# A change to a kernel

A Trainium2 kernel in raw Bass. Each change is traced through the code before it is run; then its result is given, and at the end why.

## The inputs

From the reference program:

~~~python
D_MODEL = 1024
BATCH = 1
SEQ = 256
DEPTH = 1
MLSTM_HEADS = 4
MLSTM_WIDTH = D_MODEL
MLSTM_HEAD_DIM = MLSTM_WIDTH // MLSTM_HEADS
MLSTM_CHUNK = 64
CONV_WIDTH = 4
ATTN_PATTERNS = ((128, 1), (512, 4), (2048, 16))
ATTN_GROUP_HEADS = 4
ATTN_HEAD_DIM = 128
ATTN_HEADS = ATTN_GROUP_HEADS * len(ATTN_PATTERNS)
ATTN_WIDTH = ATTN_HEADS * ATTN_HEAD_DIM
ATTN_OUT_WIDTH = ATTN_GROUP_HEADS * ATTN_HEAD_DIM
ATTN_BLOCK = 128
ALIBI_MAX_BIAS = 8.0
N_EXPERTS = 16
N_EXPERT_GROUPS = 4
EXPERTS_PER_GROUP = N_EXPERTS // N_EXPERT_GROUPS
TOP_K = 2
D_FF_EXPERT = 512
IN_SPLITS = (MLSTM_WIDTH, MLSTM_WIDTH, MLSTM_WIDTH, MLSTM_WIDTH, 2 * MLSTM_HEADS,
             ATTN_WIDTH, ATTN_WIDTH, ATTN_WIDTH, D_MODEL, D_MODEL)
IN_COLS = sum(IN_SPLITS)
EPS = 1e-6
kernel_name = "hybrid_mlstm_dilated_alibi_moe_block"
_drawn_inputs = setup_inputs
def setup_inputs(seed: int = 0) -> dict:
    key = jax.random.key(seed)
    ks = jax.random.split(key, 24)
    nrm = lambda k, shape, s: jax.random.normal(k, shape, jnp.float32) * s
    D, H = D_MODEL, MLSTM_HEADS
    i_b = nrm(ks[5], (DEPTH, H), 0.1)
    f_b = jnp.linspace(3.0, 6.0, H, dtype=jnp.float32)[None, :] + nrm(ks[6], (DEPTH, H), 0.1)
    return {
        "x": nrm(ks[0], (BATCH, SEQ, D), 1.0),
        "c": nrm(ks[1], (BATCH, D), 1.0),
        "ada_w": nrm(ks[2], (DEPTH, D, 6 * D), 0.5 * D ** -0.5),
        "ada_b": nrm(ks[3], (DEPTH, 6 * D), 0.02),
        "w_in": nrm(ks[4], (DEPTH, D, IN_COLS), D ** -0.5),
        "mlstm_conv": nrm(ks[7], (DEPTH, CONV_WIDTH, 2 * MLSTM_WIDTH), CONV_WIDTH ** -0.5),
        "mlstm_gate_b": jnp.concatenate([i_b, f_b], axis=-1),
        "mlstm_norm_g": 1.0 + nrm(ks[8], (DEPTH, MLSTM_WIDTH), 0.02),
        "w_branch_m": nrm(ks[9], (DEPTH, MLSTM_WIDTH, D), MLSTM_WIDTH ** -0.5),
        "w_branch_a": nrm(ks[10], (DEPTH, ATTN_OUT_WIDTH, D), ATTN_OUT_WIDTH ** -0.5),
        "w_out": nrm(ks[11], (DEPTH, D, D), D ** -0.5),
        "router_w": nrm(ks[12], (D, N_EXPERTS), D ** -0.5),
        "router_b": nrm(ks[13], (N_EXPERTS,), 0.01),
        "w_gate_e": nrm(ks[14], (DEPTH, N_EXPERTS, D, D_FF_EXPERT), D ** -0.5),
        "w_up_e": nrm(ks[15], (DEPTH, N_EXPERTS, D, D_FF_EXPERT), D ** -0.5),
        "w_down_e": nrm(ks[16], (DEPTH, N_EXPERTS, D_FF_EXPERT, D), D_FF_EXPERT ** -0.5),
        "norm_mix_g": 1.0 + nrm(ks[17], (DEPTH, D), 0.02),
        "norm_ffn_g": 1.0 + nrm(ks[18], (DEPTH, D), 0.02),
        "final_norm_g": 1.0 + nrm(ks[19], (D,), 0.02),
    }
def setup_inputs(seed=0):
    import zlib
    import numpy as np
    out = dict(_drawn_inputs(seed))
    spreads = {}
    factors = {'mlstm_norm_g': 8.0, 'norm_mix_g': 5.663, 'norm_ffn_g': 2.811, 'final_norm_g': 2.838}
    for name, (base, spread) in spreads.items():
        noise = np.random.default_rng([zlib.crc32(name.encode()), seed]).standard_normal(out[name].shape)
        drawn = base * np.exp(spread * noise) if base else spread * noise
        out[name] = __import__('jax').numpy.asarray(drawn.astype(out[name].dtype))
    for name, factor in factors.items():
        out[name] = (out[name] * factor).astype(out[name].dtype)
    return out
~~~

## The kernel

This version passes the check below. Parts that the changes do not touch are left out, as marked.

~~~python
import math
from contextlib import ExitStack
import concourse.bass as bass
from concourse import mybir
ALU = mybir.AluOpType
ACT = mybir.ActivationFunctionType
F32 = mybir.dt.float32
F32R = mybir.dt.float32r
I32 = mybir.dt.int32
AX_X = mybir.AxisListType.X
P = 128
D = 1024
KT = D // P
T = 256
TT = T // P
NB = 512
KB = 4
EPS = 1e-6
NEG = -1e30
MH, MD = 4, 256
AH, AD, AG = 12, 128, 3
AM = AH // AG
PATTERNS = ((128, 1), (512, 4), (2048, 16))
NE, FF = 16, 512
GROUPS, PER = 4, 4
SLOTS = 64
VISITS = T // SLOTS
RAW, RING = 4, 3
IF_AT = 4 * D
IF_N = 2 * MH
IN_GROUPS = (
# ... lines 32 to 40 left out
GROUP_LIST = IN_GROUPS + [("bm", 0, True), ("bm", NB, True), ("ba", 0, True), ("ba", NB, True),
                          ("wo", 0, False), ("wo", NB, False)]
EARLY = 3
BLOCKS = [(_g, _h * KB, _h == 0, _h == 1) for _h in range(2) for _g in range(EARLY)]
# ... lines 45 to 48 left out
LAST_BLOCK = {g: b for b, (g, _, _, end) in enumerate(BLOCKS) if end}
NBLK = len(BLOCKS)
BLK_IN = 2 * len(IN_GROUPS)
AHEAD = RING - 1
CONV_AT = {3: (0, 0), 4: (0, 1), 5: (1, 0), 6: (1, 1), 7: (2, 0), 8: (3, 0), 9: (3, 1), 10: (2, 1)}
# ... lines 54 to 80 left out
RSLOTS = 19
CHUNKS = 2 * PAIRS * 6
def near(start, kk, k):
    return slice(start + kk // k * k * P + kk % k, start + (kk // k + 1) * k * P, k)
def nearby(row):
    return row.rearrange("q (h p k) -> q h k p", p=P, k=KB)
def dealt(row):
    return row.rearrange("q (h k p) -> q h k p", p=P, k=KB)
PARTS = [(matrix, half) for matrix in ("gate", "up", "down") for half in range(2)]
NPART = len(PARTS)
def build(nc, A, out):
    with ExitStack() as ctx:
        base = (nc.sbuf_base + 63) // 64 * 64
        ctx.enter_context(nc.sbuf_tensor("arena", [P, (nc.sbuf_usable_end - base) // 4 - 32], F32))
        K = 1024
# ... lines 96 to 106 left out
        def sem(name):
            return ctx.enter_context(nc.semaphore(name))
        raw = [at(f"raw{i}", 8 * i, [P, KB, NB]) for i in range(RAW)]
        hi = [at(f"hi{i}", 32 + 8 * i, [P, KB, NB], F32R) for i in range(RING)]
        lo = [at(f"lo{i}", 56 + 8 * i, [P, KB, NB], F32R) for i in range(RING)]
# ... lines 112 to 135 left out
        x_res = at("x_res", 164, [P, TT, D])
        mod = at("mod", 172, [P, 4, D])
# ... lines 138 to 143 left out
        scratch = at("scratch", 136, [P, TT, NB])
        x_res_t = [at("x_res_t0", 188, [P, KB, T]), at("x_res_t1", 156, [P, KB, T])]
        rt = at("rt", 160, [P, 16, TT, NE])
        squares = at("squares", 162, [P, NB])
        xg_hi = at("xg_hi", 120, [P, TT, D], F32R)
        xg_lo = at("xg_lo", 128, [P, TT, D], F32R)
        xe_t = at("xe_t", 156, [P, KT, 4 * SLOTS])
        onehot = at("onehot", 136, [P, TT, 4 * SLOTS], F32R)
# ... lines 152 to 165 left out
        ident = small("ident", [P, P])
        ones = small("ones", [P, P])
# ... lines 168 to 175 left out
        slot_tab = at("slot_tab", tables_at, [P, TT, VISITS * NE + 2])
        comb_tab = at("comb_tab", tables_at + 544 / K, [P, TT, VISITS * NE + 2])
        slot_off = at("slot_off", tables_at + 1088 / K, [P, VISITS, NE])
        rw_scaled = at("rw_scaled", tables_at + 1344 / K, [P, KT, NE])
        shift_part = at("shift_part", tables_at + 1344 / K + 512 / K, [P, KT, NE])
        slot_id = bias_a[:, 0:SLOTS]
        tri_lt = bias_a[:, 128:256]
# ... lines 183 to 190 left out
        st = small("st", [P, 40])
# ... lines 192 to 202 left out
        logit_shift = small("logit_shift", [P, NE])
# ... lines 204 to 206 left out
        many = small("many", [P, 2])
        many_i = small("many_i", [P, 2], I32)
        ps = [ctx.enter_context(nc.psum_tensor(f"ps{i}", [P, 512], F32)) for i in range(8)]
# ... lines 210 to 215 left out
        hi_ready, lo_ready, block_done = sem("hi_ready"), sem("lo_ready"), sem("block_done")
        evac_act, evac_dve = sem("evac_act"), sem("evac_dve")
        consts_ready, acc_zero, ones_column = sem("consts_ready"), sem("acc_zero"), sem("ones_column")
        pick_zero, pick_ready = sem("pick_zero"), sem("pick_ready")
        pool_step, act_step, dve_step = sem("pool_step"), sem("act_step"), sem("dve_step")
        pe_side, act_side, dve_side = sem("pe_side"), sem("act_side"), sem("dve_side")
        qk_ready = sem("qk_ready")
        x_again, fin_loaded = sem("x_again"), sem("fin_loaded")
        ring_loaded = [sem(f"ring_loaded{i}") for i in range(RSLOTS)]
# ... lines 225 to 230 stand in the diff
            "sg_ready", "he_ready", "he_turned", "he_t_ready", "y_out", "y_hi_ready", "y_split"))
        moe_done, squared, last_var, last_sqrt, last_rms, out_early, out_act, out_dve, stored = (sem(n) for n in (
            "moe_done", "squared", "last_var", "last_sqrt", "last_rms", "out_early", "out_act", "out_dve", "stored"))
        order = {"pe": [], "act": [], "dve": []}
        def plan():
# ... lines 236 to 242 left out
            for s in range(NBLK):
# ... lines 244 to 300 left out
                if s == LAST_BLOCK[25]:
# ... lines 302 to 310 stand in the diff
        made = {"pe": 0, "act": 0, "dve": 0}
        def after(eng, *events):
            for e in events:
                engine, count = where[e]
                eng.wait_ge(side_sem[engine], count)
        def event(ins, name):
            engine, count = where[name]
            made[engine] += 1
            assert made[engine] == count, (name, made[engine], count)
            ins.then_inc(side_sem[engine], 1)
        def stepper(eng, s):
            count = [0]
            def step(ins):
                count[0] += 1
                ins.then_inc(s, 1)
                eng.wait_ge(s, count[0])
# ... lines 327 to 333 left out
        def evacuated(eng, g):
            e = evac_engine(g)
            groups = [x for x in range(len(GROUP_LIST)) if evac_engine(x) == e]
            if e == "dve":
                groups = conv_order + groups[len(conv_order):]
            eng.wait_ge(evac_dve if e == "dve" else evac_act, groups.index(g) + 1)
# ... lines 340 to 354 left out
        def block_source(item):
# ... lines 356 to 359 left out
            g, k0, _, _ = BLOCKS[n]
            name, c, _ = GROUP_LIST[g]
            w = {"bm": "w_branch_m", "ba": "w_branch_a", "wo": "w_out"}.get(name, "w_in")
# ... lines 363 to 368 stand in the diff
        def _(sp):
            sp.dma_start(cs[:], A["c"].rearrange("b (p k) -> (b p) k", k=KT)).then_inc(c_loaded, 16)
            sp.dma_start(x_in[:], A["x"][0].rearrange("(t p) n -> p t n", p=P)).then_inc(x_loaded, 16)
            matrices = {"gate": A["w_gate_e"][0], "up": A["w_up_e"][0], "down": A["w_down_e"][0]}
            def load(slot, p, part, e):
                matrix, half = PARTS[part]
# ... lines 375 to 413 left out
            for n in range(4, RSLOTS):
# ... lines 415 to 424 left out
                if n in (11, 12):
                    used_up(sp, ("w", NBLK - 13 + n))
# ... lines 427 to 433 stand in the diff
                load_chunk(n)
# ... lines 435 to 462 left out
        def _(pool):
# ... lines 464 to 486 left out
            pool.dma_start(gate_b[:], A["mlstm_gate_b"][0:1, :].broadcast_to([P, IF_N])).then_inc(small_loaded, 16)
# ... lines 488 to 494 stand in the diff
        @block.scalar
        def _(act):
            A_ = nc.scalar.activation
            step = stepper(act, act_step)
            def split_hi(b):
                src = raw_here(act, ("w", b))
                if b >= RING:
                    act.wait_ge(block_done, b - RING + 1)
                nc.scalar.copy(hi[b % RING][:], src[:]).then_inc(hi_ready, 1)
# ... lines 504 to 549 left out
# ... lines 550 to 557 stand in the diff
                    act.wait_ge(small_loaded, 64)
                    event(nc.scalar.copy(wif[:, :, 0:IF_N], w_if[:]), "wif_hi")
                if s in CONV_AT:
                    gq, half = CONV_AT[s]
                    act.wait_ge(block_done, LAST_BLOCK[gq] + 1)
# ... lines 563 to 663 left out
                if s in (LAST_BLOCK[23], LAST_BLOCK[24]):
                    j = s - LAST_BLOCK[23]
                    half = slice(KB * j, KB * (j + 1))
                    after(act, f"y_f32_{j}", "ffn_col")
# ... lines 668 to 675 stand in the diff
                    for t in range(TT):
# ... lines 677 to 703 stand in the diff
            def turn_out(n):
                act.wait_ge(he_turned, n + 1)
                nc.scalar.copy(he_t[:], ps[6][:].rearrange("p (k s) -> p k s", k=FF // P)).then_inc(he_t_ready, 1)
# ... lines 707 to 723 left out
            def last_norm():
# ... lines 725 to 734 left out
# ... lines 735 to 743 stand in the diff
                gate_silu(p)
                turn_out(p)
                if p % 2 and p < PAIRS - 1:
                    for kb in (0, 2):
                        act.wait_ge(gathered, 4 * (p // 2 + 1) + kb + 1)
# ... lines 749 to 770 left out
# ... lines 771 to 784 stand in the diff
# ... lines 785 to 804 left out
                V.scalar_tensor_tensor(out=dst, in0=src[:].rearrange("p k n -> p (k n)"), scalar=cs[:, k:k + 1], in1=dst,
                                       op0=ALU.mult, op1=ALU.add).then_inc(ada_done, 1)
            def inv_rms(ss, var, name):
                event(V.tensor_scalar(var, ss, 1.0 / D, EPS, ALU.mult, ALU.add), name)
            after(dve, "x_ss")
            inv_rms(st[:, 0:2], st[:, 2:4], "x_var")
# ... lines 811 to 816 stand in the diff
                    cols = slice(n * T, (n + 1) * T)
# ... lines 818 to 848 left out
# ... lines 849 to 855 stand in the diff
# ... lines 856 to 886 left out
                if end and kind == "ba":
                    j = col // NB
                    for n, bank in enumerate(banks):
                        view = sig_ga[:, 4 * j + 2 * n:4 * j + 2 * n + 2, :]
                        ins = V.tensor_tensor(view, ps[bank][:].rearrange("p (c t) -> p c t", c=2), view, ALU.mult)
                    ins.then_inc(evac_dve, 1)
# ... lines 893 to 901 stand in the diff
# ... lines 902 to 906 left out
                        for t in range(TT):
                            view = x_res[:, t, col:col + NB]
                            ins = V.tensor_tensor(view, view, scratch[:, t, :], ALU.add)
# ... lines 910 to 933 stand in the diff
                    dve.wait_ge(consts_ready, 4)
# ... lines 935 to 1039 left out
                if s == FFN_COL_AT[1]:
# ... lines 1041 to 1048 left out
                    event(V.tensor_reduce(logit_shift[:], shift_part[:].rearrange("p k n -> p n k"), AX_X, ALU.add), "shift_sum")
# ... lines 1050 to 1100 stand in the diff
            for t in range(TT):
# ... lines 1102 to 1116 stand in the diff
                        onehot[:, t, :].rearrange("p (e s) -> p e s", e=4),
# ... lines 1118 to 1128 stand in the diff
                    ins.then_inc(y_out, 1)
            def split_y(h):
                cols = slice(h * NB, (h + 1) * NB)
                V.tensor_tensor(y_lo_e[:, cols], y_e[:, cols], y_hi_e[:, cols].bitcast(F32), ALU.subtract).then_inc(y_split, 1)
# ... lines 1133 to 1141 left out
            def split_weights(parts, src, count):
# ... lines 1143 to 1162 stand in the diff
                    gate_y()
# ... lines 1164 to 1223 left out
        def _(pe):
# ... lines 1225 to 1260 left out
            def logits(t, h):
                for k in range(KB):
                    ins = mm(ps[4][:, t * NE:(t + 1) * NE], x_res_t[h][:, k, t * P:(t + 1) * P], rw_scaled[:, KB * h + k, :],
                             start=(t == 0 and h == 0 and k == 0), stop=(h == 1 and k == KB - 1), skip_group_check=True)
                return ins
            for s, (g, k0, first, end) in enumerate(BLOCKS):
# ... lines 1267 to 1289 left out
                elif channel_major:
                    for c in range(4):
# ... lines 1292 to 1301 left out
                        for k in range(KB):
                            if s == EARLY - 1 and c == 3 and k == 2:
                                mod_columns(1, 7)
                            for n, (w, x) in enumerate(((w_hi, x_hi), (w_hi, x_lo), (w_lo, x_hi))):
                                ins = mm(dst, w[:, k, cols], x[:, k0 + k, :],
                                         start=(first and c % 2 == 0 and k == 0 and n == 0),
                                         stop=(end and k == KB - 1 and n == 2), skip_group_check=True)
# ... lines 1309 to 1323 stand in the diff
                            logits(0, 0)
# ... lines 1325 to 1445 left out
                if s == LAST_BLOCK[25] + 1:
                    after(pe, "x1_0", "mod0")
                    for t in range(TT):
                        for k in range(KB):
# ... lines 1450 to 1484 stand in the diff
                    for part in parts:
                        x = (xg_hi, xg_lo)[part]
                        for t in range(TT):
                            ins = mm(dst, x[:, t, kk * P:(kk + 1) * P], onehot[:, t, 0:cols],
                                     start=(part == 0 and kk % 2 == 0 and t == 0), stop=(part == 1 and t == TT - 1),
# ... lines 1490 to 1497 stand in the diff
                        ins = mm(ps[bank][64 * s:64 * s + 64, :], xe_t[:, kk, col + s * SLOTS:col + (s + 1) * SLOTS], w[:, k, :],
                                 start=(kk == 0), stop=(kk == KT - 1))
                        if k == KB - 1:
                            ins.then_inc(chunk_used, 1)
# ... lines 1502 to 1536 left out
            def group_slots(g):
                slots = [(2 * g + e) % RSLOTS for e in range(2)]
# ... lines 1539 to 1560 stand in the diff
                pe.wait_ge(y_out, 2 * p)
# ... lines 1562 to 1568 left out
                if p:
# ... lines 1570 to 1579 stand in the diff
# ... lines 1580 to 1582 left out
                    pe.wait_ge(xe_act, 2 * q + 1)
# ... lines 1584 to 1657 left out
~~~

## The check

Each version is built for the chip and then run in the instruction-level simulator with its race detector on. The run must end, and the outputs must be finite and agree with the reference within bounds. A version can fail by a data race, a semaphore race, a deadlock, NaN or inf, wrong values, a read of memory that it has not written, or a refusal by the build. The simulator fills memory that was never written with NaN and refuses most reads of bytes that still belong to an earlier tile.

## Change 1, to the kernel above

~~~diff
--- before.py
+++ after.py
@@ -225,6 +225,7 @@
         last_loaded = [sem(f"last_loaded{e}") for e in range(2)]
         chunk_used = sem("chunk_used")
         xg_split, weights_high, weights_split = sem("xg_split"), sem("weights_high"), sem("weights_split")
+        xe_early = sem("xe_early")
         onehot_ready, slots_turned, gathered, xe_act, xe_dve, scat_ready, scattered = (sem(n) for n in (
             "onehot_ready", "slots_turned", "gathered", "xe_act", "xe_dve", "scat_ready", "scattered"))
         sg_ready, he_ready, he_turned, he_t_ready, y_out, y_hi_ready, y_split = (sem(n) for n in (
@@ -302,9 +303,11 @@
                     dve += ["x1_0"]; act.append("x1_ss0")
                 if s == LAST_BLOCK[25] + 1:
                     pe.append("x1_turn0"); act.append("x1_turned0")
-            pe += ["wo_t0", "x1_turn1_t0", "x1_turn1_t1", "logits", "bcast3", "rank_sums"]
-            act += ["x1_ss1_t0", "x1_turned1_t0", "x1_ss1_t1", "x1_turned1_t1", "x1_sqrt", "scores", "xg_hi0", "xg_hi1", "mod3"]
-            dve += ["x1_1_t0", "x1_1_t1", "x1_var", "x1_rms", "logits_all", "picked", "ranks", "many"]
+            pe += ["wo_t0", "wo_t1_0", "x1_turn1_t0", "logits0", "x1_turn1_t1", "logits1", "bcast3", "rank_sums"]
+            act += ["x1_ss1_t0", "x1_turned1_t0", "x1_sqrt0", "x1_ss1_t1_0", "x1_ss1_t1_1", "x1_turned1_t1", "x1_sqrt1", "scores",
+                    "xg_hi0_0", "xg_hi1_0", "mod3", "xg_hi0_1", "xg_hi1_1"]
+            dve += ["x1_1_t0", "x1_var0", "x1_rms0", "x1_1_t1_0", "x1_1_t1_1", "logits_all0", "x1_copied1_t1", "x1_var1", "x1_rms1",
+                    "logits_all1", "picked", "rank0", "ranks", "comb", "many"]
         plan()
         side_sem = {"pe": pe_side, "act": act_side, "dve": dve_side}
         where = {n: (e, i + 1) for e, names in order.items() for i, n in enumerate(names)}
@@ -363,6 +366,8 @@
             return A[w][0].rearrange("(k p) n -> p k n", p=P)[:, k0:k0 + KB, c:c + NB]
         def hm_bank(h, k):
             return ps[(0, 1, 4, 5)[2 * h + k // 2]][:, (k % 2) * T:(k % 2 + 1) * T]
+        def last_bank(h):
+            return (ps[3], ps[6])[h][:, 0:T]
         m_i, m_f, m_abs, m_lf, m_cum, m_ng, m_g, m_floor, m_den, m_ss, m_rec, m_tmp = range(12)
         block = ctx.enter_context(nc.Block())
         @block.sync
@@ -427,7 +432,7 @@
                 if n in (13, 15, 17):
                     sp.wait_ge(block_done, NBLK - 2 + (n - 13) // 2)
                 load_chunk(n)
-            after(sp, "logits")
+            after(sp, "logits1")
             sp.dma_start(fin_g[:], A["final_norm_g"].rearrange("(a n) -> a n", a=1).broadcast_to([P, D])).then_inc(fin_loaded, 16)
             for n in range(RSLOTS, CHUNKS - 4):
                 sp.wait_ge(chunk_used, n - RSLOTS + 1)
@@ -488,7 +493,7 @@
             pool.dma_start(rw[:].rearrange("p (h k) n -> p h (k n)", h=2), A["router_w"].rearrange("(h p k) n -> p h (k n)", h=2, p=P)).then_inc(small_loaded, 16)
             pool.dma_start(rb[:], A["router_b"].rearrange("(a n) -> a n", a=1).broadcast_to([P, NE])).then_inc(small_loaded, 16)
             after(pool, "a_prob3")
-            nc.gpsimd.iota(slot_id, pattern=[[1, SLOTS]], base=0, channel_multiplier=0,
+            nc.gpsimd.iota(slot_id, pattern=[[1, SLOTS]], base=1, channel_multiplier=0,
                            allow_small_or_imprecise_dtypes=True).then_inc(consts_ready, 1)
             nc.gpsimd.affine_select(out=tri_lt, in_=ones[:], compare_op=ALU.is_ge, fill=0.0, base=-1,
                                     pattern=[[1, P]], channel_multiplier=-1).then_inc(consts_ready, 1)
@@ -550,8 +555,10 @@
             split_first(0)
             split_hi(1)
             for s in range(NBLK):
-                if s + AHEAD < NBLK and s + AHEAD != EARLY:
+                if s + AHEAD < NBLK and s + AHEAD != EARLY and s != LAST_BLOCK[24]:
                     split_hi(s + AHEAD)
+                if s == LAST_BLOCK[23]:
+                    split_hi(LAST_BLOCK[24] + AHEAD)
                 if s == 1:
                     split_first(1)
                 if s == WIF_AT:
@@ -668,8 +675,8 @@
                     event(nc.scalar.copy(y_hi[:, half, :], sig_gm[:, half, :]), f"y_hi{j}")
                 if s == LAST_BLOCK[25]:
                     after(act, "x1_0")
-                    step(A_(squares[:], x_res[:, 0, 0:NB], ACT.Square, accum_out=st[:, 8:9]))
-                    event(A_(squares[:], x_res[:, 1, 0:NB], ACT.Square, accum_out=st[:, 9:10]), "x1_ss0")
+                    step(A_(squares[:], x_res[:, 0, 0:NB], ACT.Square, scale=1.0 / 32.0, accum_out=st[:, 8:9]))
+                    event(A_(squares[:], x_res[:, 1, 0:NB], ACT.Square, scale=1.0 / 32.0, accum_out=st[:, 9:10]), "x1_ss0")
                     A_(st[:, 30:31], st[:, 2:3], ACT.Sqrt)
                 if s == LAST_BLOCK[25] + 1:
                     after(act, "x1_turn0")
@@ -677,27 +684,40 @@
                         ins = nc.scalar.copy(x_res_t[0][:, :, t * P:(t + 1) * P],
                                              ps[4 + t][:].rearrange("p (c t) -> p c t", c=KB))
                     event(ins, "x1_turned0")
-            for t in range(TT):
-                after(act, f"x1_1_t{t}", *(("x1_ss0",) if t == 0 else ("x1_ss1_t0",)))
-                event(A_(squares[:], x_res[:, t, NB:D], ACT.Square, accum_out=st[:, 10 + t:11 + t]), f"x1_ss1_t{t}")
-                after(act, f"x1_turn1_t{t}")
-                event(nc.scalar.copy(x_res_t[1][:, :, t * P:(t + 1) * P], ps[6 + t][:].rearrange("p (c t) -> p c t", c=KB)),
-                      f"x1_turned1_t{t}")
-            after(act, "x1_var")
-            event(A_(st[:, 24:26], st[:, 24:26], ACT.Sqrt), "x1_sqrt")
-            after(act, "logits_all")
+            def x1_square(t, cols, at_st, name, *befores):
+                after(act, *befores)
+                event(A_(squares[:, 0:cols.stop - cols.start], x_res[:, t, cols], ACT.Square, scale=1.0 / 32.0,
+                         accum_out=st[:, at_st:at_st + 1]), name)
+            def x1_root(t):
+                after(act, f"x1_var{t}")
+                event(A_(st[:, 24 + t:25 + t], st[:, 24 + t:25 + t], ACT.Sqrt), f"x1_sqrt{t}")
+            x1_square(0, slice(NB, D), 10, "x1_ss1_t0", "x1_1_t0", "x1_ss0")
+            after(act, "x1_turn1_t0")
+            event(nc.scalar.copy(x_res_t[1][:, :, 0:P], ps[1][:].rearrange("p (c t) -> p c t", c=KB)), "x1_turned1_t0")
+            x1_root(0)
+            x1_square(1, slice(NB, NB + T), 11, "x1_ss1_t1_0", "x1_1_t1_0", "x1_ss1_t0")
+            x1_square(1, slice(NB + T, D), 13, "x1_ss1_t1_1", "x1_1_t1_1", "x1_ss1_t1_0")
+            after(act, "x1_turn1_t1")
+            event(nc.scalar.copy(x_res_t[1][:, 2:4, P:T], ps[7][:, T:2 * T].rearrange("p (c t) -> p c t", c=2)), "x1_turned1_t1")
+            x1_root(1)
+            after(act, "logits_all0", "logits_all1")
             event(A_(rt[:, 0], rt[:, 1], ACT.Sigmoid), "scores")
-            for t in range(TT):
-                event(A_(dealt(xg_hi[:, t, :]), nearby(x_res[:, t, :]), ACT.Copy, scale=st[:, 14 + t:15 + t]), f"xg_hi{t}")
+            def gather_rows(t, h):
+                cols = slice(h * NB, (h + 1) * NB)
+                event(A_(dealt(xg_hi[:, t, cols]), nearby(x_res[:, t, cols]), ACT.Copy, scale=st[:, 14 + t:15 + t]), f"xg_hi{t}_{h}")
+            gather_rows(0, 0)
+            gather_rows(1, 0)
             after(act, "bcast3")
             for n in range(2):
                 ins = nc.scalar.copy(mod[:, 3, n * NB:(n + 1) * NB], ps[6 + n][:])
             event(ins, "mod3")
-            def fill_xe(kb, cols, bank):
+            gather_rows(0, 1)
+            gather_rows(1, 1)
+            def fill_xe(kb, cols, bank, done=xe_act):
                 for kk in (2 * kb, 2 * kb + 1):
                     ins = A_(xe_t[:, kk, 0:cols], ps[bank][:, (kk % 2) * T:(kk % 2) * T + cols], ACT.Identity,
                              scale=ffn_col[:, 1, kk:kk + 1], bias=ffn_col[:, 0, kk:kk + 1])
-                ins.then_inc(xe_act, 1)
+                ins.then_inc(done, 1)
             def gate_silu(n):
                 act.wait_ge(chunk_used, 2 * (n * NPART + 2))
                 A_(sg[:], ps[4][:], ACT.Silu).then_inc(sg_ready, 1)
@@ -735,9 +755,11 @@
                 last_store(0)
                 last_scale(1)
                 last_store(1)
-            for kb in (0, 2):
+            for kb in range(3):
                 act.wait_ge(gathered, kb + 1)
-                fill_xe(kb, 4 * SLOTS, 4 + kb)
+                if kb == 2:
+                    after(act, "comb")
+                fill_xe(kb, 4 * SLOTS, 4 + kb, xe_early if kb == 1 else xe_act)
             for p in range(PAIRS):
                 if p:
                     round_y(p - 1)
@@ -771,14 +793,14 @@
         def _(dve):
             V = nc.vector
             step = stepper(dve, dve_step)
-            ramp = rt[:, 15, 0, :]
-            def split_lo(b):
+            def split_lo(b, tiles=slice(0, KB)):
                 dve.wait_ge(hi_ready, whole(b) + 1)
                 if b == 2:
                     dve.wait_ge(acc_done, 1)
                 src = raw[POS[("w", b)] % RAW]
-                V.tensor_tensor(lo[b % RING][:], src[:], hi[b % RING][:].bitcast(F32), ALU.subtract
-                                ).then_inc(lo_ready, 1)
+                ins = V.tensor_tensor(lo[b % RING][:, tiles, :], src[:, tiles, :], hi[b % RING][:, tiles, :].bitcast(F32), ALU.subtract)
+                if tiles.stop == KB:
+                    ins.then_inc(lo_ready, 1)
             def ada(a):
                 if a < ADA_FIRST:
                     dve.wait_ge(ada_landed[a], 32)
@@ -811,6 +833,9 @@
             after(dve, "x_sqrt")
             event(V.reciprocal(st[:, 6:8], st[:, 4:6]), "x_rms")
             after(dve, "c_silu")
+            def mean_square(t, first, last):
+                event(V.scalar_tensor_tensor(out=st[:, 24 + t:25 + t], in0=first, scalar=EPS, in1=last, op0=ALU.add, op1=ALU.add),
+                      f"x1_var{t}")
             def rows_out(j, bank):
                 dve.wait_ge(rows_summed, (4, 6)[j])
                 for n in range(2):
@@ -849,7 +874,7 @@
             split_lo(1)
             ada(4)
             for s in range(NBLK):
-                if s + AHEAD < NBLK and s != 1:
+                if s + AHEAD < NBLK and s not in (1, LAST_BLOCK[24]):
                     split_lo(s + AHEAD)
                 if s == 0:
                     ada(5)
@@ -893,9 +918,13 @@
                     evacuated(dve, g)
                     half = slice(KB * j, KB * (j + 1))
                     event(V.tensor_tensor(sig_gm[:, half, :], sig_gm[:, half, :], sig_ga[:, half, :], ALU.add), f"y_f32_{j}")
+                    if j == 0:
+                        split_lo(LAST_BLOCK[24] + AHEAD, slice(0, 2))
                     after(dve, f"y_hi{j}")
                     event(V.tensor_tensor(y_lo[:, half, :], sig_gm[:, half, :], y_hi[:, half, :].bitcast(F32), ALU.subtract),
                           f"y_lo{j}")
+                    if j == 0:
+                        split_lo(LAST_BLOCK[24] + AHEAD, slice(2, 4))
                 if end and kind == "wo":
                     j = col // NB
                     if j == 0:
@@ -910,24 +939,34 @@
                         event(ins, "x1_0")
                         V.memset(slot_tab[:, :, VISITS * NE:VISITS * NE + 2], -1.0)
                         V.memset(comb_tab[:, :, VISITS * NE:VISITS * NE + 2], 0.0)
-                        for j in range(NE):
-                            V.memset(ramp[:, j:j + 1], float(NE - j))
+                        V.memset(rt[:, 2], 0.0)
+                        V.memset(rt[:, 11:15], 0.0)
+                        V.memset(st[:, 12:13], 0.0)
                         for v in range(VISITS):
-                            V.memset(slot_off[:, v, :], -1.0 - v * SLOTS)
+                            V.memset(slot_off[:, v, :], -1.0 * v * SLOTS)
                     else:
-                        for t in range(TT):
-                            if t == 0:
-                                after(dve, "wo_t0")
+                        after(dve, "wo_t0")
+                        step(V.tensor_tensor(scratch[:, 0, :], ps[banks[0]][:], mod[:, 0, col:col + NB], ALU.mult))
+                        event(V.tensor_tensor(x_res[:, 0, col:col + NB], x_res[:, 0, col:col + NB], scratch[:, 0, :], ALU.add), "x1_1_t0")
+                        after(dve, "x1_ss0", "x1_ss1_t0")
+                        mean_square(0, st[:, 8:9], st[:, 10:11])
+                        after(dve, "x1_sqrt0")
+                        event(V.reciprocal(st[:, 14:15], st[:, 24:25]), "x1_rms0")
+                        for n in range(2):
+                            if n == 0:
+                                after(dve, "wo_t1_0")
                             else:
                                 dve.wait_ge(block_done, s + 1)
-                            ins = V.tensor_tensor(scratch[:, t, :], ps[banks[t]][:], mod[:, 0, col:col + NB], ALU.mult)
-                            if t == 0:
+                            cols = slice(n * T, (n + 1) * T)
+                            ins = V.tensor_tensor(scratch[:, 1, cols], last_bank(n), mod[:, 0, col + n * T:col + (n + 1) * T],
+                                                  ALU.mult)
+                            if n == 0:
                                 step(ins)
                             else:
                                 ins.then_inc(evac_dve, 1)
                                 evacuated(dve, g)
-                            view = x_res[:, t, col:col + NB]
-                            event(V.tensor_tensor(view, view, scratch[:, t, :], ALU.add), f"x1_1_t{t}")
+                            view = x_res[:, 1, col + n * T:col + (n + 1) * T]
+                            event(V.tensor_tensor(view, view, scratch[:, 1, cols], ALU.add), f"x1_1_t1_{n}")
                 if s in ADA_AT:
                     ada(ADA_AT[s])
                 if s == MASKS_AT:
@@ -1050,51 +1089,71 @@
                 if s == SHIFT_LOGIT_AT:
                     after(dve, "shift_logit")
                     event(V.tensor_copy(logit_shift[:], ps[7][:, 0:NE]), "logit_shift")
-            after(dve, "x1_ss0", "x1_ss1_t0", "x1_ss1_t1")
-            step(V.tensor_tensor(st[:, 24:26], st[:, 8:10], st[:, 10:12], ALU.add))
-            inv_rms(st[:, 24:26], st[:, 24:26], "x1_var")
-            after(dve, "x1_sqrt")
-            event(V.reciprocal(st[:, 14:16], st[:, 24:26]), "x1_rms")
-            SC, SEL, IN, T1, T2, OH1, OH2, KEY, W, PICK, R = range(11)
-            after(dve, "logits", "x1_rms", "logit_shift")
-            for t in range(TT):
-                ins = V.scalar_tensor_tensor(out=rt[:, SEL, t, :], in0=ps[4][:, t * NE:(t + 1) * NE], scalar=st[:, 14 + t:15 + t],
-                                             in1=logit_shift[:], op0=ALU.mult, op1=ALU.add)
-            event(ins, "logits_all")
+            SC, SEL, GR, T1, TOP, WINS, W, R, PICK = 0, 1, 2, 3, 4, 5, 8, 10, 9
+            def scale_logits(t):
+                after(dve, f"logits{t}", f"x1_rms{t}", "logit_shift")
+                event(V.scalar_tensor_tensor(out=rt[:, SEL, t, :], in0=ps[4][:, t * NE:(t + 1) * NE], scalar=st[:, 14 + t:15 + t],
+                                             in1=logit_shift[:], op0=ALU.mult, op1=ALU.add), f"logits_all{t}")
+            scale_logits(0)
+            after(dve, "x1_ss1_t1_0")
+            step(V.tensor_tensor(st[:, 11:12], st[:, 9:10], st[:, 11:12], ALU.add))
+            after(dve, "x1_turn1_t1")
+            event(V.tensor_copy(x_res_t[1][:, 0:2, P:T], ps[7][:, 0:T].rearrange("p (c t) -> p c t", c=2)), "x1_copied1_t1")
+            after(dve, "x1_ss1_t1_1")
+            mean_square(1, st[:, 11:12], st[:, 13:14])
+            after(dve, "x1_sqrt1")
+            event(V.reciprocal(st[:, 15:16], st[:, 25:26]), "x1_rms1")
+            scale_logits(1)
             after(dve, "scores")
             step(V.tensor_tensor(rt[:, SEL], rt[:, SC], rb[:].unsqueeze(1).broadcast_to([P, TT, NE]), ALU.add))
-            sel4 = rt[:, SEL].rearrange("p t (g j) -> p (t g) j", j=PER)
-            pairs = rt[:, 12:15].rearrange("p a t e -> p (a t e)")[:, 0:TT * GROUPS * 6].rearrange("p (g j) -> p g j", j=6)
-            n = 0
-            for apart in range(1, PER):
-                width = PER - apart
-                ins = V.tensor_tensor(pairs[:, :, n:n + width], sel4[:, :, 0:width], sel4[:, :, apart:PER], ALU.add)
-                n += width
-            step(ins)
-            gscore = rt[:, T1].rearrange("p t e -> p (t e)")[:, 0:TT * GROUPS]
-            step(V.tensor_reduce(gscore, pairs, AX_X, ALU.max))
-            def one_hot_first(src3, best, key, dst3, width, pick=ALU.is_equal):
-                step(V.tensor_reduce(best, src3, AX_X, ALU.max))
-                for t in range(TT):
-                    ins = V.scalar_tensor_tensor(out=key[:, t, :], in0=src3[:, t, :], scalar=best[:, t:t + 1],
-                                                 in1=ramp[:, 0:width], op0=ALU.is_equal, op1=ALU.mult)
+            def beats(table, values):
+                for apart in range(1, PER):
+                    n = PER - apart
+                    V.tensor_tensor(table[:, :, apart:apart + 5 * (n - 1) + 1:5], values[:, :, 0:n], values[:, :, apart:PER], ALU.is_ge)
+                    low = PER * apart
+                    ins = V.tensor_tensor(table[:, :, low:low + 5 * (n - 1) + 1:5], values[:, :, apart:PER], values[:, :, 0:n], ALU.is_gt)
                 step(ins)
-                step(V.tensor_reduce(best, key, AX_X, ALU.max))
-                step(V.tensor_tensor(dst3, key, best.unsqueeze(2).broadcast_to([P, TT, width]), pick))
-            best = st[:, 24:26]
-            gs3 = gscore.rearrange("p (t g) -> p t g", t=TT)
-            key4 = rt[:, KEY, :, 0:GROUPS]
-            out_of = rt[:, T2].rearrange("p t e -> p (t e)")[:, 0:TT * GROUPS]
-            one_hot_first(gs3, best, key4, out_of.rearrange("p (t g) -> p t g", t=TT), GROUPS, ALU.not_equal)
-            step(V.scalar_tensor_tensor(out=rt[:, IN].rearrange("p t (g j) -> p (t g) j", j=PER),
-                                        in0=out_of.unsqueeze(2).broadcast_to([P, TT * GROUPS, PER]), scalar=NEG,
-                                        in1=sel4, op0=ALU.mult, op1=ALU.add))
-            one_hot_first(rt[:, IN], best, rt[:, KEY], rt[:, OH1], NE)
-            step(V.scalar_tensor_tensor(out=rt[:, IN], in0=rt[:, OH1], scalar=2 * NEG, in1=rt[:, IN],
-                                        op0=ALU.mult, op1=ALU.add))
-            one_hot_first(rt[:, IN], best, rt[:, KEY], rt[:, OH2], NE)
-            event(V.tensor_tensor(rt[:, PICK], rt[:, OH1], rt[:, OH2], ALU.add), "picked")
-            after(dve, "picked")
+            def flat(row):
+                return rt[:, row].rearrange("p t e -> p (t e)")
+            sel4 = flat(SEL).rearrange("p (g j) -> p g j", j=PER)
+            within = rt[:, 11:15].rearrange("p a t e -> p (a t e)")
+            beats(within.rearrange("p (g m) -> p g m", m=PER * PER), sel4)
+            step(V.tensor_reduce(flat(WINS), within.rearrange("p (s i) -> p s i", i=PER), AX_X, ALU.add))
+            V.tensor_scalar(flat(TOP), flat(WINS), PER - 2.5, None, ALU.is_ge)
+            step(V.scalar_tensor_tensor(out=flat(T1), in0=flat(WINS), scalar=PER - 2.5, in1=flat(SEL), op0=ALU.is_ge, op1=ALU.mult))
+            gscore = flat(W)[:, 0:TT * GROUPS]
+            step(V.tensor_reduce(gscore, flat(T1).rearrange("p (g j) -> p g j", j=PER), AX_X, ALU.add))
+            between = flat(GR)
+            beats(between.rearrange("p (t m) -> p t m", m=GROUPS * GROUPS), gscore.rearrange("p (t g) -> p t g", g=GROUPS))
+            gwins = flat(R)[:, 0:TT * GROUPS]
+            step(V.tensor_reduce(gwins, between.rearrange("p (s i) -> p s i", i=GROUPS), AX_X, ALU.add))
+            event(V.scalar_tensor_tensor(out=flat(PICK).rearrange("p (g j) -> p g j", j=PER),
+                                         in0=gwins.unsqueeze(2).broadcast_to([P, TT * GROUPS, PER]), scalar=GROUPS - 1.5,
+                                         in1=flat(TOP).rearrange("p (g j) -> p g j", j=PER), op0=ALU.is_ge, op1=ALU.mult), "picked")
+            def low_rows(t, h):
+                view = (slice(None), t, slice(h * NB, (h + 1) * NB))
+                after(dve, f"xg_hi{t}_{h}")
+                return V.scalar_tensor_tensor(out=dealt(xg_lo[view]), in0=nearby(x_res[view]), scalar=st[:, 14 + t:15 + t],
+                                              in1=dealt(xg_hi[view].bitcast(F32)), op0=ALU.mult, op1=ALU.subtract)
+            low_rows(0, 0).then_inc(xg_split, 1)
+            after(dve, "rank_sums", "picked")
+            event(V.scalar_tensor_tensor(out=rt[:, R], in0=ps[5][:, 0:TT * NE].rearrange("p (t e) -> p t e", t=TT), scalar=1.0,
+                                         in1=rt[:, PICK], op0=ALU.add, op1=ALU.mult), "rank0")
+            after(dve, "rank0")
+            dve.wait_ge(consts_ready, 6)
+            for t in range(TT):
+                ins = V.tensor_tensor(onehot[:, t, :].rearrange("p (e s) -> p e s", e=4),
+                                      slot_id.unsqueeze(1).broadcast_to([P, 4, SLOTS]),
+                                      rt[:, R, t, 0:4].unsqueeze(2).broadcast_to([P, 4, SLOTS]), ALU.is_equal)
+            ins.then_inc(onehot_ready, 1)
+            V.tensor_reduce(many[:, 0:1], ps[5][:, TT * NE:(TT + 1) * NE], AX_X, ALU.max)
+            for t in range(TT):
+                ins = V.tensor_tensor(slot_tab[:, t, 0:VISITS * NE].rearrange("p (v e) -> p v e", e=NE),
+                                      rt[:, R, t, :].unsqueeze(1).broadcast_to([P, VISITS, NE]), slot_off[:], ALU.add)
+            event(ins, "ranks")
+            low_rows(1, 0).then_inc(xg_split, 1)
+            for t in range(TT):
+                low_rows(t, 1).then_inc(xg_split, 1)
             step(V.tensor_tensor(rt[:, W], rt[:, PICK], rt[:, SC], ALU.mult))
             step(V.tensor_reduce(st[:, 26:28], rt[:, W], AX_X, ALU.add))
             step(V.reciprocal(st[:, 28:30], st[:, 26:28]))
@@ -1102,15 +1161,8 @@
                 ins = V.tensor_scalar(comb_tab[:, t, 0:VISITS * NE].rearrange("p (v e) -> p v e", e=NE),
                                       rt[:, W, t, :].unsqueeze(1).broadcast_to([P, VISITS, NE]),
                                       st[:, 28 + t:29 + t], None, ALU.mult)
-            after(dve, "rank_sums")
-            step(V.scalar_tensor_tensor(out=rt[:, R], in0=ps[4][:, 0:TT * NE].rearrange("p (t e) -> p t e", t=TT), scalar=1.0,
-                                        in1=rt[:, PICK], op0=ALU.add, op1=ALU.mult))
-            V.tensor_reduce(many[:, 0:1], ps[4][:, TT * NE:(TT + 1) * NE], AX_X, ALU.max)
-            for t in range(TT):
-                ins = V.tensor_tensor(slot_tab[:, t, 0:VISITS * NE].rearrange("p (v e) -> p v e", e=NE),
-                                      rt[:, R, t, :].unsqueeze(1).broadcast_to([P, VISITS, NE]), slot_off[:], ALU.add)
-            event(ins, "ranks")
-            after(dve, "ranks")
+            event(ins, "comb")
+            after(dve, "ranks", "comb")
             def build_onehot(q):
                 for t in range(TT):
                     ins = V.tensor_tensor(
@@ -1118,11 +1170,11 @@
                         slot_id.unsqueeze(1).broadcast_to([P, 4, SLOTS]),
                         slot_tab[:, t, 4 * q:4 * q + 4].unsqueeze(2).broadcast_to([P, 4, SLOTS]), ALU.is_equal)
                 ins.then_inc(onehot_ready, 1)
-            def fill_xe(kb, cols, bank):
+            def fill_xe(kb, cols, bank, count=1):
                 for kk in (2 * kb, 2 * kb + 1):
                     ins = V.tensor_scalar(xe_t[:, kk, 0:cols], ps[bank][:, (kk % 2) * T:(kk % 2) * T + cols],
                                           ffn_col[:, 1, kk:kk + 1], ffn_col[:, 0, kk:kk + 1], ALU.mult, ALU.add)
-                ins.then_inc(xe_dve, 1)
+                ins.then_inc(xe_dve, count)
             def gate_y(halves=(0, 1)):
                 for h in halves:
                     ins = V.tensor_tensor(y_e[:, h * NB:(h + 1) * NB], ps[6 + h][:], mod[:, 3, h * NB:(h + 1) * NB], ALU.mult)
@@ -1143,20 +1195,10 @@
                 V.tensor_copy(parts[:, :, :, 0], src).then_inc(weights_high, 1)
                 dve.wait_ge(weights_high, count)
                 return V.tensor_tensor(parts[:, :, :, 1], src, parts[:, :, :, 0].bitcast(F32), ALU.subtract)
-            dve.wait_ge(consts_ready, 6)
-            build_onehot(0)
-            for t in range(TT):
-                after(dve, f"xg_hi{t}")
-                for h in range(2):
-                    view = (slice(None), t, slice(h * NB, (h + 1) * NB))
-                    ins = V.scalar_tensor_tensor(out=dealt(xg_lo[view]), in0=nearby(x_res[view]), scalar=st[:, 14 + t:15 + t],
-                                                 in1=dealt(xg_hi[view].bitcast(F32)), op0=ALU.mult, op1=ALU.subtract)
-                ins.then_inc(xg_split, 1)
             split_weights(weights, comb_tab[:, :, 0:NE], 1).then_inc(weights_split, 1)
             event(V.tensor_scalar(many_i[:, 0:1], many[:, 0:1], float(SLOTS), None, ALU.is_gt), "many")
-            for kb in (1, 3):
-                dve.wait_ge(gathered, kb + 1)
-                fill_xe(kb, 4 * SLOTS, 4 + kb)
+            dve.wait_ge(gathered, 4)
+            fill_xe(3, 4 * SLOTS, 7, 2)
             for p in range(PAIRS):
                 if p:
                     dve.wait_ge(chunk_used, 2 * p * NPART)
@@ -1309,15 +1351,23 @@
                 else:
                     for t in range(TT):
                         rows_t = slice(t * P, (t + 1) * P)
+                        if g == len(GROUP_LIST) - 1 and t == 1:
+                            for h in range(2):
+                                for k in range(KB):
+                                    for n, (w, x) in enumerate(((w_hi, x_hi), (w_hi, x_lo), (w_lo, x_hi))):
+                                        ins = mm(last_bank(h), x[:, k0 + k, rows_t], w[:, k, h * T:(h + 1) * T],
+                                                 start=(first and k == 0 and n == 0), stop=(end and k == KB - 1 and n == 2))
+                                if end and h == 0:
+                                    event(ins, "wo_t1_0")
+                                    after(pe, "x1_1_t0")
+                                    for c in range(KB):
+                                        tr_ins = tr(ps[1][:, c * P:(c + 1) * P], x_res[:, 0, near(NB, c, KB)], ident[:])
+                                    event(tr_ins, "x1_turn1_t0")
+                            continue
                         for k in range(KB):
                             for n, (w, x) in enumerate(((w_hi, x_hi), (w_hi, x_lo), (w_lo, x_hi))):
                                 ins = mm(ps[banks[t]][:], x[:, k0 + k, rows_t], w[:, k, :],
                                          start=(first and k == 0 and n == 0), stop=(end and k == KB - 1 and n == 2))
-                            if s == NBLK - 1 and t == 1 and k == 1:
-                                after(pe, "x1_1_t0")
-                                for c in range(KB):
-                                    tr_ins = tr(ps[6][:, c * P:(c + 1) * P], x_res[:, 0, near(NB, c, KB)], ident[:])
-                                event(tr_ins, "x1_turn1_t0")
                         if s == NBLK - 1 and t == 0:
                             event(ins, "wo_t0")
                             after(pe, "x1_turned0", "logit_shift")
@@ -1450,35 +1500,29 @@
                             ins = tr(ps[4 + t][:, k * P:(k + 1) * P], x_res[:, t, near(0, k, KB)], ident[:])
                     event(ins, "x1_turn0")
             after(pe, "x1_turned1_t0")
-            logits(0, 1)
-            after(pe, "x1_1_t1")
+            event(logits(0, 1), "logits0")
+            after(pe, "x1_1_t1_0", "x1_1_t1_1")
             for k in range(KB):
                 ins = tr(ps[7][:, k * P:(k + 1) * P], x_res[:, 1, near(NB, k, KB)], ident[:])
             event(ins, "x1_turn1_t1")
-            after(pe, "x1_turned1_t1")
-            event(logits(1, 1), "logits")
+            after(pe, "x1_copied1_t1", "x1_turned1_t1")
+            event(logits(1, 1), "logits1")
             def start_sums(t, h):
                 mm(ps[2 * t + h][:], ident[:], x_res[:, t, h * NB:(h + 1) * NB], start=True, stop=False, skip_group_check=True)
-            evacuated(pe, 26)
-            for t in range(TT):
-                for h in range(2):
-                    start_sums(t, h)
             for n in range(2):
                 ins = mm(ps[6 + n][:], ones[:], mod[:, 3, n * NB:(n + 1) * NB], start=True, stop=True)
             event(ins, "bcast3")
-            def keep_busy(n):
-                for _ in range(n):
-                    mm(ps[5][:], xg_hi[:, 0, 0:P], xg_hi[:, 0, 0:NB], start=True, stop=True)
-            after(pe, "xg_hi0")
-            keep_busy(4)
-            after(pe, "logits_all", "picked")
+            evacuated(pe, 26)
+            start_sums(0, 0)
+            after(pe, "picked")
             pe.wait_ge(consts_ready, 6)
             pick = rt[:, 9]
-            mm(ps[4][:, 0:TT * NE], tri_lt, pick, start=True, stop=False, skip_group_check=True)
-            mm(ps[4][:, NE:3 * NE], ones[:], pick[:, 0, :].unsqueeze(1).broadcast_to([P, TT, NE]), start=False, stop=False,
+            mm(ps[5][:, 0:TT * NE], tri_lt, pick, start=True, stop=False, skip_group_check=True)
+            mm(ps[5][:, NE:3 * NE], ones[:], pick[:, 0, :].unsqueeze(1).broadcast_to([P, TT, NE]), start=False, stop=False,
                skip_group_check=True)
-            event(mm(ps[4][:, TT * NE:(TT + 1) * NE], ones[:], pick[:, 1, :], start=False, stop=True, skip_group_check=True),
+            event(mm(ps[5][:, TT * NE:(TT + 1) * NE], ones[:], pick[:, 1, :], start=False, stop=True, skip_group_check=True),
                   "rank_sums")
+            start_sums(0, 1)
             def gather_part(kb, cols, bank, parts=(0, 1)):
                 for kk in (2 * kb, 2 * kb + 1):
                     dst = ps[bank][:, (kk % 2) * T:(kk % 2) * T + cols]
@@ -1490,8 +1534,8 @@
                                      skip_group_check=True)
                 if parts[-1] == 1:
                     ins.then_inc(gathered, 1)
-            def gate_or_up(bank, half, slots, col):
-                for k in range(KB):
+            def gate_or_up(bank, half, slots, col, tiles=range(KB)):
+                for k in tiles:
                     kk = KB * half + k
                     for s in range(2):
                         w = ring[slots[s]][:].rearrange("p (k n) -> p k n", k=KB)
@@ -1539,22 +1583,31 @@
                 for e in range(2):
                     pe.wait_ge(ring_loaded[slots[e]], 16 * ((2 * g + e) // RSLOTS + 1))
                 return slots
-            keep_busy(3)
-            after(pe, "xg_hi1")
+            after(pe, "xg_hi0_0", "xg_hi1_0")
             pe.wait_ge(onehot_ready, 1)
-            for kb in range(4):
-                if kb == 2:
-                    after(pe, "mod3")
+            gather_part(0, 4 * SLOTS, 4, (0,))
+            after(pe, "ranks")
+            gather_part(1, 4 * SLOTS, 5, (0,))
+            pe.wait_ge(xg_split, TT)
+            for kb in range(2):
+                gather_part(kb, 4 * SLOTS, 4 + kb, (1,))
+            after(pe, "mod3", "xg_hi0_1", "xg_hi1_1")
+            for kb in (2, 3):
                 gather_part(kb, 4 * SLOTS, 4 + kb, (0,))
-            pe.wait_ge(xg_split, TT)
-            for kb in range(4):
+            slots = group_slots(0)
+            pe.wait_ge(xe_act, 1)
+            gate_or_up(4, 0, slots, 0, (0, 1))
+            pe.wait_ge(xg_split, 2 * TT)
+            for kb in (2, 3):
                 gather_part(kb, 4 * SLOTS, 4 + kb, (1,))
+            pe.wait_ge(xe_early, 1)
+            gate_or_up(4, 0, slots, 0, (2, 3))
             for p in range(PAIRS):
                 col = (p % 2) * 2 * SLOTS
-                for half in range(2):
+                for half in range(1 if p == 0 else 0, 2):
                     if p % 2 == 0:
-                        pe.wait_ge(xe_act, 2 * (p // 2) + (half + 1 if p == 0 else 2))
-                        pe.wait_ge(xe_dve, 2 * (p // 2) + (half + 1 if p == 0 else 2))
+                        pe.wait_ge(xe_act, 2 * (p // 2) + 2)
+                        pe.wait_ge(xe_dve, 2 * (p // 2) + 2)
                     else:
                         pe.wait_ge(sg_ready, p)
                     gate_or_up(4, half, group_slots(p * NPART + half), col)
@@ -1570,10 +1623,14 @@
                     pe.wait_ge(y_split, 2 * p)
                     pe.wait_ge(scat_ready, p)
                     scatter((p - 1) % 2, 0)
+                else:
+                    start_sums(1, 0)
                 pe.wait_ge(he_ready, p + 1)
                 turn_he()
                 if p:
                     scatter((p - 1) % 2, 1)
+                else:
+                    start_sums(1, 1)
                 if p % 2 and p < PAIRS - 1:
                     q = p // 2 + 1
                     pe.wait_ge(onehot_ready, q + 1)
~~~

### Trace

1. The hunks, in order.
- New semaphore `xe_early`.
- New event lists, and `last_bank` as `ps[3]`/`ps[6]`, columns 0:256.
- SP waits `logits1`. `slot_id` gets base 1 and `slot_off` becomes -64v.
- ACT: `split_hi(LAST_BLOCK[24]+2)` moves one block earlier. Square gets scale 1/32. Columns 512:1024 of row tile 1 are squared in two halves, roots are taken per tile, `xg_hi` is made in halves, and `fill_xe` covers kb 0, 1, 2.
- DVE: `split_lo` is halved. It also gets memsets of `rt` rows 2 and 11:15, per-tile norms, win-count routing, an early `onehot`, `low_rows`, event `comb`, and `fill_xe(3, ..., 7, 2)`.
- PE: tile 1 of the last group goes to two banks and `x1_turn1_t0` to `ps[1]`. `rank_sums` moves to `ps[5]`, gathers are interleaved with the first gate chunk, and `start_sums` is spread out.

2. Do events come out in list order, as `assert made[engine] == count` demands?
- PE emits wo_t0, wo_t1_0, x1_turn1_t0, logits0, x1_turn1_t1, logits1, bcast3, rank_sums.
- ACT emits x1_ss1_t0, turned1_t0, sqrt0, ss1_t1_0, ss1_t1_1, turned1_t1, sqrt1, scores, xg_hi0_0, xg_hi1_0, mod3, xg_hi0_1, xg_hi1_1.
- DVE emits x1_1_t0, var0, rms0, x1_1_t1_0, x1_1_t1_1, logits_all0, copied, var1, rms1, logits_all1, picked, rank0, ranks, comb, many.
All three match.

3. Does moving the split break the counted order of `hi_ready` and `lo_ready`? `j = s - LAST_BLOCK[23]` over the two blocks must give 0 and 1, so `LAST_BLOCK[24] = LAST_BLOCK[23]+1`. Call them L and L+1. ACT at s=L splits L+2, then L+3, and skips at L+1. DVE splits lo L+2 at the top of s=L, then L+3 in two halves, incrementing only when `tiles.stop == KB`. The order is kept. `split_hi(L+3)` waits `block_done >= L+1`, meaning block L is done, and block L needs none of the later ACT work. DVE's first half waits `hi_ready`, so ring slot L%3 is free of PE reads. `y_hi0` comes after `split_hi(L+3)` on ACT, and DVE's own split half does not need it. There is no cycle.

4. The last block.
- PE finishes tile 0 (`wo_t0`), then h=0 in `ps[3]` (`wo_t1_0`), then the transposes to `ps[1]` after `x1_1_t0`, then h=1 in `ps[6]`.
- DVE reads `ps[3]` while PE writes `ps[6]`, so the banks differ.
- Each half has its own `start`, and a start clears only its own bank.
- Tile 1 goes through `last_bank` in both blocks of the group, so the accumulation is whole.
- Is `ps[6]` free one block earlier than before? Its prior readers are in omitted lines. The printed `y_hi` code waits `ffn_col` before that, and no printed reader remains open.
- DVE waits `x1_sqrt0`. ACT reaches it after `x1_turn1_t0`, whose transposes wait for `x1_1_t0`. This closes without a cycle.

5. Norm arithmetic: (x/32)² = x²/1024 = x²/D. Tile 0 is st8+EPS+st10. Tile 1 is st11 := st9+st11, then st11+EPS+st13. `squares` is rewritten only after the previous ss event. The values agree with the old ones.

6. Bank 4 logits: DVE reads columns 0:16 after `logits0`. Can PE write columns 16:32 at the same time? `logits(1,1)` waits `x1_copied1_t1`, which DVE emits after `logits_all0`. That is ordered.

7. Bank 7: after `x1_turn1_t1`, ACT reads columns 256:512 and DVE reads 0:256, and nothing orders the two. No bytes are written, so this is no byte race. The Trainium skill's page on PSUM (Partial Sum Buffer) counts two engines reading one bank and quadrant as a collision. Whether the check's detector flags read against read is not in the code. This stays the open risk.

8. Routing.
- For apart=1, the positions are 1, 6, 11 (i beats i+1) and 4, 9, 14 (strict reverse). For apart=3 they are 3 and 12. Diagonals 0, 5, 10, 15 come from the memset of rows 11:15, which hold 4*32 = 128 = 8*16 floats.
- Row sums give 3..0 with ties to the lower index. `>=1.5` keeps two experts. The group score is the sum of the two.
- `between` is row 2, 32 floats = 2*16. Wins `>=2.5` keep one group. The pick equals the top two of the best group.
- `gwins` in row 10 is read by `picked` before `rank0` overwrites it, and `after(dve,"rank0")` covers the next read.
- Before the memsets, rows 2 and 11:14 lie in the same 160–162 KiB table whose row 15 the old ramp wrote at this point. Earlier tenants are in omitted lines.

9. Slots: R is rank+1 for picked experts and 0 otherwise, against ids 1..64. With offset -64v, v=0 matches 1..64 and v=3 matches 193..256. Zero becomes 0, -64, ..., and padding is -1, so none of them match. The early onehot uses `R[t, 0:4]`, equal to `slot_tab` at q=0, v=0.

10. Bank 5: `rank_sums` starts after `picked`, and ACT's earlier read ended at `x1_turned0`. DVE's `rank0` and `many` reads precede `ranks` in its queue, and PE waits `ranks` before `gather_part(1,...,5)`. Bank 4 is covered by `onehot_ready`, banks 6 and 7 by `mod3`.

11. Gathers: kb 0,1 use columns 0:512, exactly `xg_hi*_0`. The first two `xg_split` increments are `low_rows(0,0)` and `(1,0)`, so TT=2 suffices. The other two precede the wait for 4. Part 1 accumulates on part 0, since each bank gets no second start. `gathered` rises 1..4 in kb order.

12. `xe_t` spans 156–164 KiB. kk 0–3 overlie `x_res_t[1]`, last read by logits1. kk 4,5 overlie `rt`, and ACT waits `comb` for kb=2, DVE's last `rt` read. kk 6,7 overlie `squares`, done by then. The first gate tiles wait `xe_act` 1, the next `xe_early` 1. For p=0 half 1, `xe_act` is 2 (kb 0, 2) and `xe_dve` is 2 through the increment of 2, so later `2*(p//2)+2` counts still hold. Group 0's use is counted once, since the loop starts at half 1.

13. `start_sums(1,0)` and `(1,1)` run at p=0, before the first scatter at p=1. Banks 0–3 are free after `evacuated(pe, 26)`, with `ps[1]` read out at `x1_turned1_t0`.

14. Forecast: no certain fault was found. The riskiest new access by bytes is the `xe_t` write over `rt`, closed by `after(act, "comb")`. The remaining risks are the double read of bank 7, then the unseen earlier readers of `ps[6]`. A pass is the more likely result.

Verdict before the run: it passes the check (chance of passing: 70 in 100).

### Result

The version failed with a data race.

~~~text
PsumBankConflict: PSUM bank conflict (core 0): Activation READ(ps7) and the earlier DVE READ(ps7) both use PSUM bank 7, partitions 0-31, and nothing orders them: the earlier instruction is DVE instruction #329 and engine Activation is only synchronized with DVE instructions through #326.
Prior Instruction I-1978 : DVE TensorCopy wait:S[pe_side]>=39 out=[dt.float32@x_res_t1_114_set+128:[[1024, 128], [256, 2], [1, 128]]] in=[dt.float32@ps7_set:[[512, 128], [1, 256]]]  update:S[dve_side]++1
Current Instruction I-1152 : ACT TensorCopy wait:S[pe_side]>=39 out=[dt.float32@x_res_t1_114_set+640:[[1024, 128], [256, 2], [1, 128]]] in=[dt.float32@ps7_set+256:[[512, 128], [1, 256]]]  update:S[act_side]++1
~~~

## Trying a fix

Step 7 found it. Current I-1152 is the ACT copy of `ps[7]` columns 256:512. Prior I-1978, DVE #329, is `x1_copied1_t1`. Both wait only for `pe_side` 39, and ACT is synchronized through DVE #326. ACT needs a wait on DVE's copy.

~~~diff
--- before.py
+++ after.py
@@ -698,5 +698,5 @@
             x1_square(1, slice(NB, NB + T), 11, "x1_ss1_t1_0", "x1_1_t1_0", "x1_ss1_t0")
             x1_square(1, slice(NB + T, D), 13, "x1_ss1_t1_1", "x1_1_t1_1", "x1_ss1_t1_0")
-            after(act, "x1_turn1_t1")
+            after(act, "x1_turn1_t1", "x1_copied1_t1")
             event(nc.scalar.copy(x_res_t[1][:, 2:4, P:T], ps[7][:, T:2 * T].rearrange("p (c t) -> p c t", c=2)), "x1_turned1_t1")
             x1_root(1)
~~~

ACT now reads bank 7 only after DVE's copy is complete. DVE's copy needs `logits_all0` and `x1_ss1_t1_0`, whose ACT inputs are all issued before the new wait, so no cycle forms and no count changes. The other printed bank handovers are ordered. What remains is a second fault hidden behind this one, such as an unseen earlier tenant of `rt` or reader of `ps[6]`. Chance of passing: 83 in 100.

The patched version passed the check.

The run confirms that ordering ACT's copy after `x1_copied1_t1` removes the conflict and that no cycle forms; it does not show the result on a chip. The patch cures the fault. It gives up the overlap of the two copies, and ACT's copy now also follows `logits_all0` and the `st[:, 11:12]` add. Making DVE wait for `x1_turned1_t1` before its copy is another place to mend, untested.

## Why change 1 failed

The rule is on the Trainium skill's PSUM page: two engines on one bank and quadrant at once collide, even for two reads of disjoint columns. Before the change, ACT alone copied the turned blocks out of `ps[6 + t]`, so no two engines shared a bank for those reads.

A chip would be harmed too when the reads overlap: the page measured error 1004 and mostly wrong read data. This kernel was not run on one.

The trace in hindsight. Step 7 found the exact pair and recorded that nothing orders it. It then left the matter open with "Whether the check's detector flags read against read is not in the code." Step 14 placed it among "remaining risks" and forecast a pass.

The assumption was that two reads without a byte overlap might be tolerated. The PSUM page cited in that same step says "reads against reads included", with disjoint columns of one bank measured as colliding. The check also promises a race detector. A missing order between the two copies is enough, whether or not they overlap in one particular run.

The unseen earlier readers of `ps[6]`, named as a further risk, stay the same in the patched version and brought no failure there.

To carry over. When one PSUM evacuation is split between ScalarE and VectorE, check that the halves lie in different banks (or quadrants) or are ordered by a wait; disjoint columns and read-only access do not make one bank safe.
